# A change to a kernel

A Trainium2 kernel in raw Bass. Each change is traced through the code before it is run; then its result is given, and at the end why.

## The inputs

From the reference program:

~~~python
D_MODEL = 1024
BATCH = 1
SEQ = 512
DEPTH = 2
DEC_BATCH = 8
DEC_SEQ = 1
PAST_LEN = 2048
PAGE_SIZE = 128
N_META = 16
N_HEADS = 8
HEAD_DIM = 64
N_KV_HEADS = 4
GROUP = N_HEADS // N_KV_HEADS
ROT_DIM = HEAD_DIM // 4
ROPE_THETA = 500000.0
ATT_W = N_HEADS * HEAD_DIM
KV_W = N_KV_HEADS * HEAD_DIM
N_IDX_HEADS = 8
IDX_DIM = 64
IDX_ROT_DIM = IDX_DIM // 4
IDX_W_SCALE = (N_IDX_HEADS * IDX_DIM) ** -0.5
TOPK_MAX = 256
QBLOCK = 128
N_REC_HEADS = 4
REC_KEY_DIM = 128
REC_VAL_DIM = 128
REC_W = N_REC_HEADS * REC_KEY_DIM
REC_V = N_REC_HEADS * REC_VAL_DIM
REC_CHUNK = 64
D_FF = -(-8 * D_MODEL // (3 * 256)) * 256
EPS = 1e-6
SPLIT_SIZES = (ATT_W, KV_W, KV_W, N_IDX_HEADS * IDX_DIM, IDX_DIM, N_IDX_HEADS,
               REC_W, REC_W, REC_V, REC_V, D_MODEL, D_MODEL)
D_IN = sum(SPLIT_SIZES)
kernel_name = "meta_dsa_hgrn2_gated_hybrid_step"
_drawn_inputs = setup_inputs
def setup_inputs(seed: int = 0) -> dict:
    key = jax.random.key(seed)
    ks = jax.random.split(key, 24)
    f32 = jnp.float32
    n_pages = PAST_LEN // PAGE_SIZE
    n_pool = (DEC_BATCH * n_pages * 5) // 4
    def nrm(k, shape, scale):
        return jax.random.normal(k, shape, f32) * scale
    def gain(k, shape):
        return 1.0 + 0.01 * jax.random.normal(k, shape, f32)
    page_table = jax.random.permutation(ks[7], n_pool)[:DEC_BATCH * n_pages].reshape(DEC_BATCH, n_pages).astype(jnp.int32)
    return {
        "x_prompt": nrm(ks[0], (BATCH, SEQ, D_MODEL), 1.0),
        "x_sample": nrm(ks[1], (DEC_BATCH, DEC_SEQ, D_MODEL), 1.0),
        "cache_k": nrm(ks[2], (DEPTH, n_pool, PAGE_SIZE, N_KV_HEADS, HEAD_DIM), 1.0),
        "cache_v": nrm(ks[3], (DEPTH, n_pool, PAGE_SIZE, N_KV_HEADS, HEAD_DIM), 1.0),
        "cache_idx_k": nrm(ks[4], (DEPTH, n_pool, PAGE_SIZE, IDX_DIM), 1.0),
        "state_rec": nrm(ks[5], (DEPTH, DEC_BATCH, N_REC_HEADS, REC_KEY_DIM, REC_VAL_DIM), 0.5),
        "page_table": page_table,
        "meta_tokens": nrm(ks[6], (N_META, D_MODEL), 1.0),
        "w_in": nrm(ks[8], (DEPTH, D_MODEL, D_IN), D_MODEL ** -0.5),
        "norm_mix": gain(ks[9], (DEPTH, D_MODEL)),
        "q_norm": gain(ks[10], (DEPTH, HEAD_DIM)),
        "k_norm": gain(ks[11], (DEPTH, HEAD_DIM)),
        "lb_raw": nrm(ks[12], (DEPTH, REC_W), 0.1),
        "rec_norm": gain(ks[13], (DEPTH, REC_VAL_DIM)),
        "w_pa": nrm(ks[14], (DEPTH, ATT_W, D_MODEL), ATT_W ** -0.5),
        "w_pb": nrm(ks[15], (DEPTH, REC_V, D_MODEL), REC_V ** -0.5),
        "w_o": nrm(ks[16], (DEPTH, D_MODEL, D_MODEL), D_MODEL ** -0.5),
        "norm_ffn": gain(ks[17], (DEPTH, D_MODEL)),
        "w_gu": nrm(ks[18], (DEPTH, D_MODEL, 2 * D_FF), D_MODEL ** -0.5),
        "w_down": nrm(ks[19], (DEPTH, D_FF, D_MODEL), D_FF ** -0.5),
    }
def setup_inputs(seed=0):
    import zlib
    import numpy as np
    out = dict(_drawn_inputs(seed))
    spreads = {}
    factors = {'norm_mix': 4.014, 'q_norm': 8.0, 'k_norm': 5.218, 'rec_norm': 8.0, 'norm_ffn': 4.936}
    for name, (base, spread) in spreads.items():
        noise = np.random.default_rng([zlib.crc32(name.encode()), seed]).standard_normal(out[name].shape)
        drawn = base * np.exp(spread * noise) if base else spread * noise
        out[name] = __import__('jax').numpy.asarray(drawn.astype(out[name].dtype))
    for name, factor in factors.items():
        out[name] = (out[name] * factor).astype(out[name].dtype)
    return out
~~~

## The kernel

This version passes the check below. Parts that the changes do not touch are left out, as marked.

~~~python
def constants():
    import numpy as np
    P, T, TP = 128, 536, 528
    parts, where, at = [], {}, 0
    def add(name, a):
        nonlocal at
        full = np.zeros((P, a.shape[1]), np.float32)
        full[: a.shape[0]] = a
        where[name] = (at, a.shape[0], a.shape[1])
        parts.append(full)
        at += a.shape[1]
    i = np.arange(P)
# ... lines 13 to 16 left out
    for base in (0, 64):
# ... lines 18 to 48 left out
    for lev in range(7):
# ... lines 50 to 54 left out
def build(nc, t, out):
# ... lines 56 to 61 left out
    P = 128
    DEPTH, DM, DFF = 2, 1024, 2816
    NP, NB = 512, 8
    META = 16
    TP = NP + META
    T = TP + NB
    HT = T // 2
    KT = DM // P
# ... lines 70 to 74 left out
    TILES = [(128 * j, min(128, TP - 128 * j)) for j in range(5)]
# ... lines 76 to 79 left out
    HALVES = [64, 32, 16, 8, 4, 2, 1]
# ... lines 81 to 93 left out
    items = ["norm1"] + [("rope", n) for n in (12, 8, 9, 10, 11)]
    items += ["sample_w", "swapped_i", ("sumsq", 4), "index_weights", ("sumsq", 5), ("rope", 4), "new_key_dots",
              ("key_turn", 0)]
    for r in range(8):
        if r < 7:
            items.append(("key_turn", r + 1))
        items += [("key_dots", r)] + IN_ROUND.get(r, [])
    items += ["sample_v"] + [("tokens", j) for j in range(5)]
    items += ["new_score"]
    items += [("dots", j, h) for j in range(1, 5) for h in range(8)]
    items += ["ties", "starts"]
    BEHIND = {7: ["new_flag", ("slots", 0), ("slots", 1)], 8: [("slots", 2), ("slots", 3)], 13: [("sel_turn", 0)],
              14: [("sel_dots", 0), ("sel_turn", 1)], 15: [("sel_dots", 1), ("sel_turn", 2)],
              16: [("sel_dots", 2), ("sel_turn", 3)], 17: [("sel_dots", 3)], 18: ["sel_rows"], 20: ["sel_probs"],
              21: ["sel_pv"], 22: ["sel_swap"]}
    for n in sorted(BEHIND):
        items += BEHIND[n]
    for n in range(4):
# ... lines 112 to 120 stand in the diff
    items += ["rec_sums"] + [("rec_spread", h) for h in range(4)]
    items += ["norm2"]
    if len(items) % 2:
        items.append("none")
    ITEM = {name: n for n, name in enumerate(items)}
    ITEMS = len(items)
    csts, where = t["constants"], t["where"]
    ctx = ExitStack()
    with ctx:
        def sb(name, shape, dt=f32):
            return ctx.enter_context(nc.sbuf_tensor(name, shape, dt))
# ... lines 132 to 138 stand in the diff
        cst = sb("cst", [P, t["resident"]])
        level_mask = sb("level_mask", [P, 8, P], u8)
        params = sb("params", [P, DEPTH + 1, 27])
        par = sb("par", [P, 27])
        mix_gain = sb("mix_gain", [P, KT])
# ... lines 144 to 159 left out
        new_score = sb("new_score", [NB, 1])
# ... lines 161 to 164 left out
        flag = sb("flag", [NB, 1])
        row_base = sb("row_base", [P, 1])
        s_tok = sb("s_tok", [NB, 328])
        w_tok = sb("w_tok", [P, 5, 8])
        w_page = sb("w_page", [P, 8, 8])
        w_new = sb("w_new", [NB, 8, 8])
        swapped = sb("swapped", [P, 8, NB])
        q_idx = sb("q_idx", [P, P])
        q_sel = sb("q_sel", [P, 2, NB, 8])
        sc_page = sb("sc_page", [P, P + 1])
        new_tmp = sb("new_tmp", [NB, 64])
        sel_s = sb("sel_s", [P, 2, 64])
        sel_p = sb("sel_p", [64, 260])
        sel_c = sb("sel_c", [64, 4])
        sel_new = sb("sel_new", [64, 8])
        sel_pT = sb("sel_pT", [P, 192])
# ... lines 181 to 187 stand in the diff
                n *= d
            n *= 1 if dt == u8 else 4
            assert offset + n <= size, (name, offset + n, size)
            return nc.alloc_sbuf_tensor_at(name, shape, dt, offset=base + offset)
        TB = T * 4
        A = place("proj_att", [P, 13, T], 0)
        PB0 = 29248
        B = place("proj_rec", [P, 16, T], PB0)
# ... lines 196 to 198 left out
        o = PB0 + 16 * TB
        tok = place("tok", [P, 5, 584], o); o_tok = o; o += 5 * 584 * 4
        k_dup = place("k_dup", [P, 2, T], o); o += 2 * TB
        sc = place("sc", [P, 1680], o); o_sc = o; o += 1680 * 4
        ki_dup = place("ki_dup", [P, T], o); o_ss = o; o += TB
# ... lines 204 to 206 left out
        rnorm = place("rnorm", [P, T], o_ss + TB)
        k_sel = place("k_sel", [P, 16, 256], 6 * TB)
        v_sel = place("v_sel", [P, 16, 256], o_v)
        o_p = 6 * TB
# ... lines 211 to 217 left out
        slot_b = place("slot_b", [P, NB, 2, P], o_p + 6 * 544 + 2048)
        slot_x = place("slot_x", [P, 2, 2, 136], o_v)
        E = place("E", [P, 2, TP], o_ss)
        pT = place("pT", [P, 2, 5, P], o_ss + 2 * TP * 4)
        sel_turned = [place("sel_turned", [P, 512], o_ss)[:, :], state[:, :, :].rearrange("p a b -> p (a b)")]
        sq = place("sq", [P, 2, T], o_v)
        std = place("std", [P, T], o_v + 2 * TB)
        tmp = place("tmp", [P, 2, T], o_v + 3 * TB)
        rope = place("rope", [P, 2, T], o_v + 5 * TB)
        relu = place("relu", [P, 2, TP], o_v + 5 * TB)
# ... lines 228 to 234 stand in the diff
        rec_hl = place("rec_hl", [P, 2, 4, T], o_tok + 8 * TB, f32r)
        v_tok = place("v_tok", [P, 5, 512], o_tok + 8 * TB)
        decayed = place("decayed", [P, 2, 512], o_tok + 8 * TB + 10240)
        v_s = place("v_s", [NB, 512], o_tok + 8 * TB + 14336)
        k_s = place("k_s", [NB, 512], 8 * TB + 4 * TP * 4)
        o_A = o_tok + 16 * TB
        Asc = place("Asc", [P, 4, 512], o_A)
        Atail = place("Atail", [16, 4, 16], o_A + 8192)
        v_blk = place("v_blk", [NB, NB, P], o_A + 8448)
        merged = place("merged", [P, 2, KT, T], 0, f32r)
        att_f = place("att_f", [P, KT, T], KT * TB)
        gate_dram = nc.dram_tensor("gate_scratch", [KT, P, 2, T], f32)
        mix = place("mix", [P, 2, T], 18 * TB)
        hidden = place("hidden", [P, 2, 12, T], 0, f32r)
        silu = place("silu", [P, T], 24 * TB)
        act_f = place("act_f", [P, T], 25 * TB)
        x_rows = place("x_rows", [P, 5, DM], 0)
        y_rows = place("y_rows", [P, 2, DM], 12 * TB)
        level_f = place("level_f", [P, 8, P], 12 * TB)
        acc = [ctx.enter_context(nc.psum_tensor(f"acc{i}", [P, 2, 512], f32)) for i in range(2)]
        work = [ctx.enter_context(nc.psum_tensor(f"work{i}", [P, 1024], f32)) for i in range(2)]
        def gate_in(which, k):
            return normed[:, which, k, :].bitcast(f32)
# ... lines 258 to 274 left out
        S = {n: sem(n) for n in (
            "vector_order scalar_order gpsimd_order loads_ready x_landed x_ready par_ready squares squares_used "
            "normed_hi normed_lo square_sum rec_acted gate_acted silu_done up_scaled qk_squares qk_normed roped dup_landed ki_dup_landed rope_landed "
            "page_rows_ready pages_gathered0 pages_gathered1 index_done dots_done topk bounds_exp x_turned "
            "weights_ready count_ready count_done list_part mask_counts slots_ready flag_ready "
            "masks_ready setup rows_ready k_gathered0 k_gathered1 k_gathered2 k_gathered3 v_gathered row_mask exps probs att_hi att_lo q_sel_ready "
# ... lines 281 to 286 left out
        def wait(eng, name, L, per, n):
            eng.wait_ge(S[name], L * per + n)
        def hold(eng):
            eng.sem_inc(S["held"], 1)
        def slot_of(item):
            return ITEM[item] % 2
        def wait_filled(eng, L, item):
            eng.wait_ge(filled[ITEM[item] % 2], L * (ITEMS // 2) + ITEM[item] // 2 + 1)
            return work[ITEM[item] % 2][:, :]
# ... lines 296 to 320 left out
        def _(sync):
# ... lines 322 to 343 left out
            for l in range(DEPTH):
# ... lines 345 to 348 left out
                for at, src in ((16, t["q_norm"][l]), (17, t["k_norm"][l])):
                    for half in range(2):
                        sync.dma_start(params[64 * half:64 * half + 64, l, at:at + 1],
                                       src.rearrange("(p o) -> p o", o=1)).then_inc(S["loads_ready"], 16)
            with sync.Fori(0, DEPTH) as L:
                def load(u, q, slot, src, kt):
# ... lines 355 to 358 left out
                    sync.dma_start(raw[slot][:, 0:kt, :], src).then_inc(raw_ready[slot], 16)
# ... lines 360 to 364 left out
                for n, tile in enumerate(A_TILES):
# ... lines 366 to 373 left out
                    for i in range(4):
                        load(UC + g * 4 + i, UC // 4 + g, i,
                             cols(t["w_in"], g * 256 + 3656 + (i % 2) * 1024 + (i // 2) * P), KT)
                def load_merge(n):
# ... lines 378 to 389 stand in the diff
                hold(sync)
                kp, vp, kip, ksm, vsm, kism = out[2], out[3], out[4], out[6], out[7], out[8]
                for dst, lo, n in ((kp, 0, 256), (vp, 256, 256), (kip, 512, 64)):
                    d = dst[ds(L, 1), 0, :, :].rearrange("l t c -> (l t) c")
# ... lines 394 to 399 left out
                for h in range(4):
                    if h < 2:
                        wait(sync, "k_decayed", L, 1, 1)
                        hold(sync)
                        wait_filled(sync, L, "k_sample")
                        hold(sync)
                    else:
                        sync.wait_ge(S["s0_stored"], L * 64 + 16 * (h - 1))
                        hold(sync)
                        wait_filled(sync, L, ("rec_sample", h - 2))
                        hold(sync)
# ... lines 411 to 416 stand in the diff
                wait(sync, "state_ready", L, 20, 20)
                sync.dma_start(out[5][ds(L, 1), 0, :, :, :].rearrange("l h k v -> k (l h) v"), state[:, :, :])\
                    .then_inc(S["state_stored"], 16)
                hold(sync)
# ... lines 421 to 438 left out
            for j, (r0, n) in enumerate(TILES_ALL):
# ... lines 440 to 453 left out
        def _(pool):
            pool.wait_ge(S["par_ready"], 1)
            with pool.Fori(0, DEPTH) as L:
                def rest(u, slot, kt):
                    s = slot % 2
                    pool.wait_ge(hi_done, L * UNITS + u + 5)
                    pool.tensor_tensor(w_lo[s][:, 0:kt, :], raw[slot][:, 0:kt, :], w_hi[s][:, 0:kt, :].bitcast(f32),
                                       ALU.subtract).then_inc(lo_done, 1)
# ... lines 462 to 511 left out
                def gather(part):
                    src, dst, done = ((t["cache_k"], k_sel, f"k_gathered{part % 4}"),
# ... lines 514 to 528 left out
                pool.memset(Asc[:, :, :], 0.0).then_inc(S["scores_cleared"], 1)
                pool.memset(Atail[:, :, :], 0.0).then_inc(S["scores_cleared"], 1)
# ... lines 531 to 544 left out
        def _(pe):
            ident = C("ident")
            def transpose(dst, src):
                k = src.shape[0]
                return pe.transpose(dst, src, ident[0:k, 0:k])
# ... lines 550 to 558 left out
            with pe.Fori(0, DEPTH) as L:
                def begin(item):
                    pe.wait_ge(drained[slot_of(item)], L * (ITEMS // 2) + ITEM[item] // 2 + 1)
                    return work[slot_of(item)][:, :]
                def finish(mm, item):
                    mm.then_inc(filled[slot_of(item)], 1)
# ... lines 565 to 693 left out
                for j in range(1, 5):
                    r0, n = TILES[j]
# ... lines 696 to 799 left out
                def qk(h, j):
                    r0, n = TILES[j]
# ... lines 802 to 805 left out
                    kv, p0 = h // 2, 64 * (h % 2)
# ... lines 807 to 812 left out
                def turn(h, j):
                    r0, n = TILES[j]
# ... lines 815 to 822 left out
                def pv(n2, j):
                    r0, n = TILES[j]
                    ps = begin(("pv", n2, j))
# ... lines 826 to 832 left out
                    finish(mm, ("pv", n2, j))
# ... lines 834 to 843 left out
                            qk(2 * nn + 1, nj)
                        turn(2 * n2, j)
                        turn(2 * n2 + 1, j)
                        pv(n2, j)
# ... lines 848 to 881 stand in the diff
                    if h == 0:
                        wait_drained(pe, L, "k_sample")
                    wait(pe, "v_blk_ready", L, 4, h + 1)
                    for half in range(2):
                        mm = pe.matmul(ps[:, half * 512:(half + 1) * 512], k_s[:, h * P:(h + 1) * P],
                                       v_blk[:, half * 4:half * 4 + 4, :], start=True, stop=True)
                    finish(mm, ("rank1", h))
                def rec_sample(h):
                    ps = begin(("rec_sample", h))
                    wait(pe, "s0_ready", L, 32, 8 * h + 8)
                    for b in range(NB):
                        mm = pe.matmul(ps[:, b:b + 1], s0[:, h % 2, b, :], B[:, h, TP + b:TP + b + 1], start=True, stop=True)
                    finish(mm, ("rec_sample", h))
                for c in range(5):
                    r0, n = TILES[c]
                    ps = begin(("decayed", c))
                    wait(pe, "k_decayed", L, 1, 1)
                    for h in range(4):
                        mm = transpose(ps[0:n, h * P:(h + 1) * P], X1[:, h, r0:r0 + n])
                    finish(mm, ("decayed", c))
                    ps = begin(("rec_out", c))
                    wait(pe, "q_decayed", L, 1, 1)
                    wait(pe, "state_ready", L, 20, 4 * c) if c else wait(pe, "forget", L, 9, 9)
                    for h in range(4):
                        a = Asc[:, h, c * P:(c + 1) * P] if c < 4 else Atail[:, h, :]
# ... lines 907 to 919 left out
                wait(pe, "att_hi", L, 4, 4)
                wait(pe, "att_lo", L, 4, 4)
# ... lines 922 to 982 left out
        def _(act):
# ... lines 984 to 987 left out
            def gain_hi(k, gain):
                act.activation(normed[:, 0, k, :], x[:, k, :], ACT.Copy, scale=gain).then_inc(S["normed_hi"], 1)
# ... lines 990 to 997 left out
            act.activation(lb_tmp[:, 2:4, :], lb_tmp[:, 0:2, :], ACT.Exp).then_inc(S["bounds_exp"], 1)
# ... lines 999 to 1003 left out
            with act.Fori(0, DEPTH) as L:
                so = Order(act, S["scalar_order"], L, SCA)
                def drain_to(dst, item, func=ACT.Copy, src=None, **kw):
                    ps = wait_filled(act, L, item)
                    act.activation(dst, ps if src is None else src, func, **kw).then_inc(drained[slot_of(item)], 1)
                def root(item):
                    drain_to(halves(rnorm[:, :]), item, ACT.Sqrt, pair(work[slot_of(item)]), scale=1.0 / DM, bias=eps[:, 0:1])
# ... lines 1011 to 1024 left out
                def qk_square(m):
# ... lines 1026 to 1029 left out
                    act.activation(sq[:, m % 2, :], A[:, order[m], :], ACT.Square).then_inc(S["qk_squares"], 1)
                def head_root(m):
# ... lines 1032 to 1034 left out
                    drain_to(halves(std[:, :]), ("sumsq", n), ACT.Sqrt, pair(work[slot_of(("sumsq", n))]),
                             scale=1.0 / 64, bias=eps[:, 0:1])
                def key_turn(r):
                    if r >= 2:
                        wait_filled(act, L, ("key_dots", r - 2))
                    drain_to(idx_turned[:, r % 2, :], ("key_turn", r))
                def key_dots(r):
                    if r >= 2:
                        wait(act, "index_done", L, 9, r)
                    drain_to(idx_relu[:, r % 2, :], ("key_dots", r), ACT.Relu)
# ... lines 1045 to 1049 left out
                drain_to(s_tok[:, 256:328], "sample_w", src=work[slot_of("sample_w")][0:NB, 0:72])
                wait(act, "roped", L, 11, 1)
                act.dma_start(ki_dup[64:128, :], A[0:64, 12, :]).then_inc(S["ki_dup_landed"], 16)
                split_front(9)
                drain_to(swapped[:, 4:8, :].rearrange("p a b -> p (a b)"), "swapped_i",
                         src=work[slot_of("swapped_i")][:, 0:32])
# ... lines 1056 to 1059 left out
                drain_to(new_tmp[:, :], "new_key_dots", ACT.Relu, work[slot_of("new_key_dots")][0:NB, 0:64])
                key_turn(0)
                for r in range(8):
# ... lines 1063 to 1071 left out
                    for step in IN_ROUND.get(r, ()):
                        if step == "swapped_q":
                            drain_to(swapped[:, 0:4, :].rearrange("p a b -> p (a b)"), "swapped_q",
                                     src=work[slot_of("swapped_q")][:, 0:32])
# ... lines 1076 to 1081 left out
                    if r == 5:
                        wait(act, "roped", L, 11, 7)
                        for m in range(2):
                            act.dma_start(k_dup[0:64, m, :], A[64:128, 4 + m, :]).then_inc(S["dup_landed"], 16)
                            act.dma_start(k_dup[64:128, m, :], A[0:64, 4 + m, :]).then_inc(S["dup_landed"], 16)
                act.drain().then_inc(hi_done, 3)
                drain_to(s_tok[:, 0:256], "sample_v", src=work[slot_of("sample_v")][0:NB, 0:256])
                for j, (r0, n) in enumerate(TILES_ALL):
                    drain_to(tok[0:n, j, :], ("tokens", j), src=work[slot_of(("tokens", j))][0:n, 0:584])
# ... lines 1091 to 1099 left out
                for j in range(1, 5):
                    n = TILES[j][1]
                    for h in range(8):
# ... lines 1103 to 1106 left out
                        drain_to(relu_buf(m, n, w), ("dots", j, h), ACT.Relu, work[slot_of(("dots", j, h))][0:n, 0:w])
                        if m >= 4 and m % 4 == 0:
                            rec_unit(m // 4 - 1)
                def sel_turn(r):
# ... lines 1111 to 1116 left out
                    act.activation(sel_turned[1], ps[:, 512:1024], ACT.Copy).then_inc(drained[slot_of(("sel_turn", r))], 1)
# ... lines 1118 to 1146 left out
                for n2 in range(4):
                    for j in range(5):
                        n, w = TILES[j][1], WIDTH[j]
                        for s in range(2):
                            e = n2 * 10 + j * 2 + s
                            wait(act, "row_mask", L, 40, e + 1)
                            act.activation(E[0:n, s, 0:w], E[0:n, s, 0:w], ACT.Exp, bias=row_st[0:n, s, 1:2],
                                           accum_out=row_st[0:n, s, 2:3]).then_inc(S["exps"], 1)
                        for s in range(2):
                            h = 2 * n2 + s
                            ps = wait_filled(act, L, ("turn", h, j))
                            if j < 4:
                                act.activation(pT[:, s, 0:j + 1, 0:n], ps[:, 0:(j + 1) * P].rearrange("p (c t) -> p c t", t=P),
                                               ACT.Copy).then_inc(drained[slot_of(("turn", h, j))], 1)
                            else:
                                so(act.activation(pT[:, s, 0:4, 0:n], ps[:, 0:512].rearrange("p (c t) -> p c t", t=P)[:, :, 0:n],
                                                  ACT.Copy))
                                act.activation(pT[0:16, s, 4, 0:n], ps[0:16, 512:512 + n], ACT.Copy)\
                                    .then_inc(drained[slot_of(("turn", h, j))], 1)
                        r0 = TILES[j][0]
                        drain_to(A[:, n2, r0:r0 + n], ("pv", n2, j), src=work[slot_of(("pv", n2, j))][:, 0:n])
                for h in range(4):
                    wait(act, "forget", L, 9, 2 * h + 2)
                    act.activation(B[:, 4 + h, 0:TP], B[:, 4 + h, 0:TP], ACT.Ln).then_inc(S["log_forget"], 1)
                for n in range(4):
                    if n == 0:
                        wait_drained(act, L, ("pv", 3, 3))
                        hold(act)
                        wait_drained(act, L, ("pv", 3, 4))
                        hold(act)
# ... lines 1177 to 1204 stand in the diff
                    drain_to(decayed[0:n, c % 2, :], ("decayed", c), src=work[slot_of(("decayed", c))][0:n, 0:512])
                    ps = work[slot_of(("rec_out", c))][:, 0:512].rearrange("p (h t) -> p h t", t=P)[:, :, 0:n]
                    drain_to(B[:, 8:12, r0:r0 + n], ("rec_out", c), src=ps)
                    if c:
                        drain_to(B[:, 7 + c, TP:T], ("rec_sample", c - 1), src=work[slot_of(("rec_sample", c - 1))][:, 0:NB])
                wait_drained(act, L, ("rec_sample", 3))
                wait_drained(act, L, ("rec_sample", 2))
                def rec_square(h):
                    if h >= 2:
                        wait(act, "rec_squares_used", L, 2, h - 1)
                    act.activation(sq[:, h % 2, :], B[:, 8 + h, :], ACT.Square).then_inc(S["rec_squares"], 1)
# ... lines 1216 to 1220 left out
                drain_to(halves(std[:, :]), "rec_sums", ACT.Sqrt, pair(work[slot_of("rec_sums")]), scale=1.0 / P,
# ... lines 1222 to 1224 left out
                for h in range(4):
                    wait(act, "rec_f", L, 4, h + 1)
                    act.activation(rec_hl[:, 0, h, :], B[:, 8 + h, :], ACT.Copy).then_inc(S["rec_hi"], 1)
# ... lines 1228 to 1271 left out
            for j, (r0, n) in enumerate(TILES_ALL):
# ... lines 1273 to 1277 left out
                act.activation(y_rows[0:n, j % 2, :], work[j % 2][0:n, :], ACT.Copy).then_inc(S["y_ready"], 1)
# ... lines 1279 to 1281 left out
        def _(vec):
# ... lines 1283 to 1296 left out
            for l in range(2):
                TT(lb_tmp[:, l, :], raws[:, l, :], lb_tmp[:, 4, :], ALU.subtract).then_inc(S["setup"], 1)
# ... lines 1299 to 1308 left out
            TT(params[:, 0, 19:23], lb_tmp[:, 0, :], lb_tmp[:, 0, :], ALU.subtract).then_inc(S["setup"], 1)
            TT(lb_tmp[:, 4, :], lb_tmp[:, 0, :], lb_tmp[:, 1, :], ALU.add).then_inc(S["setup"], 1)
            vec.wait_ge(S["setup"], 12)
            TT(params[:, 1, 19:23], lb_tmp[:, 4, :], lb_tmp[:, 0, :], ALU.subtract).then_inc(S["setup"], 1)
# ... lines 1313 to 1336 left out
            with vec.Fori(0, DEPTH) as L:
                vo = Order(vec, S["vector_order"], L, VEC)
                def drain_ins(ins, item):
                    ins.then_inc(drained[slot_of(item)], 1)
# ... lines 1341 to 1365 left out
                def rope_tile(n):
# ... lines 1367 to 1371 left out
                    drain_ins(TT(halves(tmp[0:rows, m % 2, :]), pair(ps)[0:rows], halves(rope[0:rows, 1, :]), ALU.mult),
                              ("rope", n))
                def qk_norm(n):
# ... lines 1375 to 1378 left out
                    STT(A[:, n, :], A[:, n, :], gain, std[:, :], ALU.mult, ALU.mult).then_inc(S["qk_normed"], 1)
                def key_score(r):
# ... lines 1381 to 1385 left out
                    vec.tensor_reduce(sc_page[:, r * 16:r * 16 + 16], buf, AX.X, ALU.add).then_inc(S["index_done"], 1)
# ... lines 1387 to 1405 left out
                drain_ins(STT(w_page[:, :, :], ps[:, 0:8].unsqueeze(1).broadcast_to((P, 8, 8)), IDX_SCALE,
# ... lines 1407 to 1419 left out
                vec.tensor_reduce(new_score[:, :], new_tmp[:, :], AX.X, ALU.add).then_inc(S["index_done"], 1)
# ... lines 1421 to 1439 left out
                for p0 in (0, 64):
                    s = p0 // 64
                    for side in range(2):
                        src = (A if side == s else swapped)[p0:p0 + 64]
                        src = src[:, s:4:2, TP:T] if side == s else src[:, s:4:2, :]
# ... lines 1445 to 1458 left out
                drain_ins(TT(sc_page[:, P:P + 1], ps[:, 0:1], C("not_last"), ALU.add), "new_score")
# ... lines 1460 to 1489 left out
                for j in range(1, 5):
# ... lines 1491 to 1508 left out
                    r0 = TILES[j][0]
# ... lines 1510 to 1516 left out
                vec.tensor_reduce(counts[:, 0:1], above[:, :], AX.X, ALU.add).then_inc(S["mask_counts"], 1)
                vec.tensor_reduce(counts[:, 1:2], equal[:, :], AX.X, ALU.add).then_inc(S["mask_counts"], 1)
# ... lines 1519 to 1526 left out
                drain_ins(TT(ties_left[:, :], ties_left[:, :], ps[:, 3:4], ALU.subtract), "ties")
# ... lines 1528 to 1532 left out
                vec.tensor_reduce(counts[:, 0:1], above[:, :], AX.X, ALU.add).then_inc(S["mask_counts"], 1)
# ... lines 1534 to 1551 left out
                drain_ins(vec.tensor_copy(lists[:, 136:137], ps[:, 0:1]), "starts")
# ... lines 1553 to 1562 left out
                for half in range(2):
                    TT(slot_b[:, :, half, :], slot_o[:, half:half + 1, :].broadcast_to((P, NB, P)),
                       C("page_row").unsqueeze(2).broadcast_to((P, NB, P)), ALU.mult).then_inc(S["slots_ready"], 1)
                hold(vec)
                next_part()
                def new_flag():
                    ps = wait_filled(vec, L, "new_flag")
                    drain_ins(vec.tensor_copy(flag[:, :], ps[0:NB, 0:1]), "new_flag")
                def pick(r):
# ... lines 1572 to 1579 left out
                    drain_ins(TT(slot_x[:, :, :, :], slot_x[:, :, :, :], got[:, :, :, 0:136], ALU.mult), ("slots", r))
# ... lines 1581 to 1593 left out
                def sel_dots(r):
                    ps = wait_filled(vec, L, ("sel_dots", r))
                    dst = sel_s[:, :, :].rearrange("p a (b c) -> p (a b) c", c=8)[:, 4 * r:4 * r + 4, :]
                    drain_ins(TT(dst, ps[:, 0:32].rearrange("p (a c) -> p a c", c=8),
# ... lines 1598 to 1604 left out
                def sel_rows():
# ... lines 1606 to 1608 left out
                    drain_ins(vec.tensor_copy(sel_p[:, 0:256], ps[0:64, 0:256]), "sel_rows")
# ... lines 1610 to 1626 left out
                def sel_probs():
                    ps = wait_filled(vec, L, "sel_probs")
                    vo(vec.tensor_copy(sel_pT[:, 0:128], ps[:, 0:128]))
                    drain_ins(vec.tensor_copy(sel_pT[0:NB, 128:192], ps[0:NB, 128:192]), "sel_probs")
                def sel_pv():
                    ps = wait_filled(vec, L, "sel_pv")
                    drain_ins(vec.tensor_copy(sel_o[:, :, :, :].rearrange("p a b c -> p (a b c)"), ps[:, 0:64]), "sel_pv")
                    wait_drained(vec, L, "sel_pv")
                def sel_swap():
                    ps = wait_filled(vec, L, "sel_swap")
                    pso = ps[:, 0:64].rearrange("p (a b c) -> p a b c", a=2, b=NB)
                    for s in range(2):
                        for side in range(2):
                            src = (sel_o[:, :, :, :] if side == s else pso)[64 * side:64 * side + 64, :, :, 2 * s + side]
                            vec.tensor_copy(A[64 * side:64 * side + 64, s:4:2, TP:T], src).then_inc(S["att_ready"], 1)
                    vec.drain().then_inc(drained[slot_of("sel_swap")], 1)
# ... lines 1643 to 1713 left out
                for h in range(4):
                    TS(B[:, 4 + h, :], B[:, 4 + h, :], par[:, 23 + h:24 + h], par[:, 19 + h:20 + h], ALU.mult, ALU.add)\
                        .then_inc(S["forget"], 1)
                    wait(vec, "forget", L, 9, 2 * h + 1)
                    TS(K[:, h, :], B[:, 4 + h, :], -1.0, 1.0, ALU.mult, ALU.add).then_inc(S["forget"], 1)
                vec.wait_ge(S["state_stored"], L * 16 + 16)
                vec.memset(state[:, :, :], 0.0).then_inc(S["forget"], 1)
                for h in range(4):
                    wait(vec, "log_forget", L, 4, h + 1)
                    for r0, n in TILES:
                        lf = B[:, 4 + h, r0:r0 + n]
                        vec.tensor_tensor_scan(lf, C("ones")[:, 0:n], lf, 0.0, ALU.mult, ALU.add)\
# ... lines 1726 to 1776 stand in the diff
                        .then_inc(S["v_blk_ready"], 1)
                wait_drained(vec, L, "v_sample")
                make_v_blk(0)
                for c in range(5):
# ... lines 1781 to 1786 left out
                    vec.drain().then_inc(drained[slot_of(("state", c))], 1)
                    if c < 4:
                        ps = wait_filled(vec, L, ("rank1", c))
                        vec.wait_ge(S[f"s0_landed{c % 2}"], L * 32 + 16 * (c // 2) + 16)
                        for b in range(NB):
                            STT(s0[:, c % 2, b, :], s0[:, c % 2, b, :], B[:, 4 + c, TP + b:TP + b + 1],
                                ps[:, b * P:(b + 1) * P], ALU.mult, ALU.add).then_inc(S["s0_ready"], 1)
                        vec.drain().then_inc(drained[slot_of(("rank1", c))], 1)
# ... lines 1795 to 1812 left out
                for h in range(4):
# ... lines 1814 to 1816 left out
                    vec.drain().then_inc(drained[slot_of(("rec_spread", h))], 1)
# ... lines 1818 to 1917 left out
~~~

## The check

Each version is built for the chip and then run in the instruction-level simulator with its race detector on. The run must end, and the outputs must be finite and agree with the reference within bounds. A version can fail by a data race, a semaphore race, a deadlock, NaN or inf, wrong values, a read of memory that it has not written, or a refusal by the build. The simulator fills memory that was never written with NaN and refuses most reads of bytes that still belong to an earlier tile. The race detector takes semaphore waits and drains, with what follows from them, as order. Queue order serves between TensorE's matmuls and transposes, except in the row-tile case below; on another engine it does not order a compute instruction's write after an earlier compute instruction's read, whatever the distance. It also counts as data races, when nothing orders them, two engines on one PSUM bank and 32-partition quadrant, reads included; two matmuls from different row tiles of one tiling mode into one bank and quadrant; and two Pool instructions in which different Q7 cores both read or both write the same 16 partitions, the cores being counted from each operand's start partition. A wait on an engine's compute instruction covers its earlier compute instructions. Most reads of SBUF or PSUM bytes last written under another tensor's name are refused, padding included.

## Change 1, to the kernel above

~~~diff
--- before.py
+++ after.py
@@ -112,9 +112,11 @@
         for j in range(5):
             items += [("turn", 2 * n, j), ("turn", 2 * n + 1, j), ("pv", n, j)]
     LEVELS = [7, 0, 1, 2, 3, 4, 5, 6]
-    turns = [("v_turn", c) for c in range(5)] + ["v_sample", "k_sample"]
+    TURNS = {0: [("v_turn", 0), ("v_turn", 1), ("v_turn", 2)], 1: [("v_turn", 3)], 2: [("v_turn", 4)], 3: ["v_sample"],
+             4: ["k_sample"]}
     for n, lev in enumerate(LEVELS):
-        items += [("level", lev, 0), ("level", lev, 1)] + ([("level_tail", lev)] if lev >= 3 else []) + turns[n:n + 1]
+        items += [("level", 7, 0), ("level", 7, 1)] if lev == 7 else [("level", lev)]
+        items += ([("level_tail", lev)] if lev >= 3 else []) + TURNS.get(n, [])
     for c in range(5):
         items += [("decayed", c), ("rec_out", c), ("state", c)]
         items += ([("rank1", c)] if c < 4 else []) + ([("rec_sample", c - 1)] if c else [])
@@ -132,7 +134,6 @@
         def sem(name):
             return ctx.enter_context(nc.semaphore(name))
         x = sb("x", [P, KT, T])
-        normed = sb("normed", [P, 2, KT, T], f32r)
         raw = [sb(f"raw{i}", [P, 8, P]) for i in range(4)]
         w_hi = [sb(f"w_hi{i}", [P, 8, P], f32r) for i in range(2)]
         w_lo = [sb(f"w_lo{i}", [P, 8, P], f32r) for i in range(2)]
@@ -181,7 +182,10 @@
         sel_o = sb("sel_o", [P, 2, NB, 4])
         row_st = sb("row_st", [P, 2, 4])
         base = (nc.sbuf_base + 63) // 64 * 64
+        base_n = base
+        base += 2 * KT * T * 4
         size = nc.sbuf_usable_end - base
+        normed = nc.alloc_sbuf_tensor_at("normed", [P, 2, KT, T], f32r, offset=base_n)
         def place(name, shape, offset, dt=f32):
             n = 1
             for d in shape[1:]:
@@ -228,7 +232,8 @@
         X1 = place("X1", [P, 4, TP], 0)
         K = place("K", [P, 4, T], 4 * TB)
         X0 = place("X0", [P, 4, TP], 8 * TB)
-        X = [X0, X1]
+        X2 = nc.alloc_sbuf_tensor_at("X2", [P, 4, TP], f32, offset=base_n + KT * TB)
+        X = [X0, X1, X2]
         s0 = place("s0", [P, 2, NB, P], 4 * TB)
         gate_out = place("gate_out", [P, 2, T], o_ss + 2 * TB)
         att_hl = place("att_hl", [P, 2, 4, T], o_tok, f32r)
@@ -378,12 +383,13 @@
                     load(UP + n, UP // 4 + n // 4, n % 4, cols(t["w_pb"] if n >= KT else t["w_pa"], n % KT * P, 0, 4), 4)
                 for n in range(4):
                     load_merge(n)
+                def gate_return(e):
+                    sync.dma_start(normed[:, e, :, :].bitcast(f32), gate_dram[:, :, e, :].rearrange("g p t -> p g t"))\
+                        .then_inc(S[f"gate_back{e}"], 16)
                 for e in range(2):
                     sync.wait_ge(S[f"gate_spilled{e}"], L * 128 + 128)
                 hold(sync)
-                for e in range(2):
-                    sync.dma_start(normed[:, e, :, :].bitcast(f32), gate_dram[:, :, e, :].rearrange("g p t -> p g t"))\
-                        .then_inc(S[f"gate_back{e}"], 16)
+                gate_return(0)
                 wait_drained(sync, L, ("tokens", 4))
                 hold(sync)
                 wait_drained(sync, L, ("tokens", 3))
@@ -411,6 +417,10 @@
                     sync.dma_start(s0[:, h % 2, :, :],
                                    t["state_rec"][ds(L, 1), :, h, :, :].rearrange("l b k v -> k (l b) v"))\
                         .then_inc(S[f"s0_landed{h % 2}"], 16)
+                    if h == 1:
+                        wait(sync, "q_decayed", L, 1, 1)
+                        hold(sync)
+                        gate_return(1)
                     if h >= 1:
                         store_state(sync, L, h - 1)
                 store_state(sync, L, 3)
@@ -848,34 +858,41 @@
                 for place_no, lev in enumerate(LEVELS):
                     if lev < 7:
                         wait(pe, "lev_ready", L, 14, 2 * lev + 2)
-                        left = right = X[lev % 2]
+                        hold(pe)
+                        left = right = X[lev % 3]
+                        ps, hs = begin(("level", lev)), HALVES[lev]
+                        for m in range(16):
+                            h, c = m // 4, m % 4
+                            late = right[:, h, c * P:(c + 1) * P].rearrange("p (b t) -> p b t", t=2 * hs)[:, :, hs:]
+                            mm = pe.matmul(ps[:, m * 64:(m + 1) * 64].rearrange("p (b t) -> p b t", t=hs),
+                                           left[:, h, c * P:(c + 1) * P], late, start=True, stop=True)
+                        finish(mm, ("level", lev))
                     else:
                         wait(pe, "forget", L, 9, 8)
                         left, right = K, B
-                    for hp in range(2):
-                        ps = begin(("level", lev, hp))
-                        for m in range(8):
-                            h, c = 2 * hp + m // 4, m % 4
-                            mm = pe.matmul(ps[:, m * P:(m + 1) * P], left[:, h, c * P:(c + 1) * P],
-                                           right[:, h, c * P:(c + 1) * P], start=True, stop=True)
-                        finish(mm, ("level", lev, hp))
+                        for hp in range(2):
+                            ps = begin(("level", lev, hp))
+                            for m in range(8):
+                                h, c = 2 * hp + m // 4, m % 4
+                                mm = pe.matmul(ps[:, m * P:(m + 1) * P], left[:, h, c * P:(c + 1) * P],
+                                               right[:, h, c * P:(c + 1) * P], start=True, stop=True)
+                            finish(mm, ("level", lev, hp))
                     if lev >= 3:
                         ps = begin(("level_tail", lev))
                         for h in range(4):
                             mm = pe.matmul(ps[0:16, h * 16:h * 16 + 16], left[:, h, 512:528], right[:, h, 512:528],
                                            start=True, stop=True)
                         finish(mm, ("level_tail", lev))
-                    if place_no < 5:
-                        r0, n = TILES[place_no]
-                        ps = begin(("v_turn", place_no))
-                        for h in range(4):
-                            mm = transpose(ps[0:n, h * P:(h + 1) * P], B[:, 8 + h, r0:r0 + n])
-                        finish(mm, ("v_turn", place_no))
-                    elif place_no < 7:
-                        name, src = (("v_sample", B[:, 8:12, TP:T]), ("k_sample", K[:, :, TP:T]))[place_no - 5]
+                    for name in TURNS.get(place_no, ()):
                         ps = begin(name)
-                        for h in range(4):
-                            mm = transpose(ps[0:NB, h * P:(h + 1) * P], src[:, h, :])
+                        if name[0] == "v_turn":
+                            r0, n = TILES[name[1]]
+                            for h in range(4):
+                                mm = transpose(ps[0:n, h * P:(h + 1) * P], B[:, 8 + h, r0:r0 + n])
+                        else:
+                            src = B[:, 8:12, TP:T] if name == "v_sample" else K[:, :, TP:T]
+                            for h in range(4):
+                                mm = transpose(ps[0:NB, h * P:(h + 1) * P], src[:, h, :])
                         finish(mm, name)
                 def rank1(h):
                     ps = begin(("rank1", h))
@@ -1177,28 +1194,33 @@
                     wait(act, "att_ready", L, 4, 4)
                     act.wait_ge(S["tok_stored"], L * 144 + 144)
                     act.activation(att_hl[:, 0, n, :], A[:, n, :], ACT.Copy).then_inc(S["att_hi"], 1)
+                def v_drain(c):
+                    n = TILES[c][1]
+                    drain_to(v_tok[0:n, c, :], ("v_turn", c), src=work[slot_of(("v_turn", c))][0:n, 0:512])
                 for lev, hs in enumerate(HALVES):
                     w = 512 if hs >= 16 else TP
+                    if lev == 0:
+                        for c in range(3):
+                            v_drain(c)
                     wait(act, "lev_diff", L, 14, 2 * lev + 2)
-                    act.activation(X[lev % 2][:, :, 0:w], X[lev % 2][:, :, 0:w], ACT.Exp).then_inc(S["lev_exp"], 1)
-                    if lev < 5:
-                        n = TILES[lev][1]
-                        drain_to(v_tok[0:n, lev, :], ("v_turn", lev), src=work[slot_of(("v_turn", lev))][0:n, 0:512])
-                    elif lev == 5:
+                    act.activation(X[lev % 3][:, :, 0:w], X[lev % 3][:, :, 0:w], ACT.Exp).then_inc(S["lev_exp"], 1)
+                    if lev in (1, 2):
+                        v_drain(lev + 2)
+                    elif lev == 3:
                         drain_to(v_s[:, :], "v_sample", src=work[slot_of("v_sample")][0:NB, 0:512])
-                    else:
+                    elif lev == 4:
                         drain_to(k_s[:, :], "k_sample", src=work[slot_of("k_sample")][0:NB, 0:512])
                 wait(act, "decay_sum", L, 20, 20)
-                wait_filled(act, L, ("level_tail", 5))
+                wait_filled(act, L, ("level_tail", 4))
                 so(act.activation(last_decay[:, :, 0:4], B[:, 4:8, 0:512].rearrange("p h (c t) -> p h c t", t=P)[:, :, :, P - 1],
                                   ACT.Exp))
                 so(act.activation(last_decay[:, :, 4:5], B[:, 4:8, TP - 1:TP], ACT.Exp))
-                act.activation(X1[:, :, :], B[:, 4:8, 0:TP], ACT.Exp).then_inc(S["decay_last"], 1)
-                wait(act, "q_decayed", L, 1, 1)
                 for c, (r0, n) in enumerate(TILES):
                     for h in range(4):
                         act.activation(X1[:, h, r0:r0 + n], B[:, 4 + h, r0:r0 + n], ACT.Exp, scale=-1.0,
                                        bias=B[:, 4 + h, r0 + n - 1:r0 + n]).then_inc(S["k_exp"], 1)
+                wait_filled(act, L, ("level_tail", 5))
+                act.activation(X2[:, :, :], B[:, 4:8, 0:TP], ACT.Exp).then_inc(S["decay_last"], 1)
                 for c, (r0, n) in enumerate(TILES):
                     if c >= 2:
                         wait_filled(act, L, ("state", c - 2))
@@ -1726,51 +1748,68 @@
                             .then_inc(S["decay_sum"], 1)
                 wait(vec, "decay_sum", L, 20, 20)
                 vo.settle()
-                def level_scores(lev, hp):
-                    ps = wait_filled(vec, L, ("level", lev, hp))
+                def diagonal(hp):
+                    ps = wait_filled(vec, L, ("level", 7, hp))
                     hold(vec)
                     drain_ins(vec.copy_predicated(
                         Asc[:, 2 * hp:2 * hp + 2, :].rearrange("p h (c t) -> p (h c) t", t=P),
-                        level_mask[:, lev:lev + 1, :].broadcast_to((P, 8, P)),
-                        ps[:, :].rearrange("p (c t) -> p c t", t=P)), ("level", lev, hp))
-                    if hp == 1 and lev >= 3:
-                        ps = wait_filled(vec, L, ("level_tail", lev))
-                        hold(vec)
-                        drain_ins(vec.copy_predicated(Atail[:, :, :], level_mask[0:16, lev:lev + 1, 0:16].broadcast_to((16, 4, 16)),
-                                                      ps[0:16, 0:64].rearrange("p (h t) -> p h t", t=16)),
-                                  ("level_tail", lev))
-                for lev, hs in enumerate(HALVES):
-                    w = 512 if hs >= 16 else TP
-                    xv = X[lev % 2][:, :, 0:w].rearrange("p h (b c) -> p h b c", c=2 * hs)
-                    if lev == 1:
-                        wait(vec, "att_lo", L, 4, 4)
-                        hold(vec)
-                    bv = B[:, 4:8, 0:w].rearrange("p h (b c) -> p h b c", c=2 * hs)
-                    qv = B[:, 0:4, 0:w].rearrange("p h (b c) -> p h b c", c=2 * hs)
-                    kv = K[:, :, 0:w].rearrange("p h (b c) -> p h b c", c=2 * hs)
+                        level_mask[:, 7:8, :].broadcast_to((P, 8, P)),
+                        ps[:, :].rearrange("p (c t) -> p c t", t=P)), ("level", 7, hp))
+                def tail_scores(lev):
+                    ps = wait_filled(vec, L, ("level_tail", lev))
+                    hold(vec)
+                    drain_ins(vec.copy_predicated(Atail[:, :, :], level_mask[0:16, lev:lev + 1, 0:16].broadcast_to((16, 4, 16)),
+                                                  ps[0:16, 0:64].rearrange("p (h t) -> p h t", t=16)),
+                              ("level_tail", lev))
+                def level_scores(lev):
+                    hs = HALVES[lev]
+                    ps = wait_filled(vec, L, ("level", lev))
+                    hold(vec)
+                    late = level_mask[:, lev, :].rearrange("p (b t) -> p b t", t=2 * hs)[:, :, hs:]
+                    drain_ins(vec.copy_predicated(
+                        Asc[:, :, :].rearrange("p h (c b t) -> p (h c) b t", c=4, t=2 * hs)[:, :, :, hs:],
+                        late.unsqueeze(1).broadcast_to((P, 16, 64 // hs, hs)),
+                        ps[:, :].rearrange("p (m b t) -> p m b t", m=16, t=hs)), ("level", lev))
+                    if lev >= 3:
+                        tail_scores(lev)
+                def level_views(lev):
+                    hs, w = HALVES[lev], (512 if HALVES[lev] >= 16 else TP)
+                    return [src[:, :, 0:w].rearrange("p h (b c) -> p h b c", c=2 * hs)
+                            for src in (X[lev % 3], B[:, 4:8, :], B[:, 0:4, :], K)] + [hs, w]
+                def level_diff(lev):
+                    xv, bv, qv, kv, hs, w = level_views(lev)
                     mid = bv[:, :, :, hs - 1:hs].broadcast_to((P, 4, w // (2 * hs), hs))
                     TT(xv[:, :, :, hs:], bv[:, :, :, hs:], mid, ALU.subtract).then_inc(S["lev_diff"], 1)
                     TT(xv[:, :, :, 0:hs], mid, bv[:, :, :, 0:hs], ALU.subtract).then_inc(S["lev_diff"], 1)
-                    if lev >= 1:
-                        level_scores(lev - 1, 0)
-                    else:
-                        for n in range(4):
-                            wait(vec, "att_hi", L, 4, n + 1)
-                            TT(att_hl[:, 1, n, :], A[:, n, :], att_hl[:, 0, n, :].bitcast(f32), ALU.subtract)\
-                                .then_inc(S["att_lo"], 1)
-                        wait(vec, "scores_cleared", L, 2, 2)
-                        level_scores(7, 0)
+                def level_product(lev):
+                    xv, bv, qv, kv, hs, w = level_views(lev)
                     wait(vec, "lev_exp", L, 7, lev + 1)
                     TT(xv[:, :, :, hs:], xv[:, :, :, hs:], qv[:, :, :, hs:], ALU.mult).then_inc(S["lev_ready"], 1)
                     TT(xv[:, :, :, 0:hs], xv[:, :, :, 0:hs], kv[:, :, :, 0:hs], ALU.mult).then_inc(S["lev_ready"], 1)
-                    level_scores(lev - 1 if lev else 7, 1)
+                level_diff(0)
+                for n in range(4):
+                    wait(vec, "att_hi", L, 4, n + 1)
+                    TT(att_hl[:, 1, n, :], A[:, n, :], att_hl[:, 0, n, :].bitcast(f32), ALU.subtract)\
+                        .then_inc(S["att_lo"], 1)
+                wait(vec, "att_lo", L, 4, 4)
+                hold(vec)
+                level_diff(1)
+                wait(vec, "scores_cleared", L, 2, 2)
+                diagonal(0)
+                level_product(0)
+                diagonal(1)
+                tail_scores(7)
+                for lev in range(1, 7):
+                    if lev < 6:
+                        level_diff(lev + 1)
+                    level_product(lev)
+                    level_scores(lev - 1)
                 wait(vec, "lev_ready", L, 14, 14)
-                wait(vec, "decay_last", L, 1, 1)
-                TT(B[:, 0:4, 0:TP], X1[:, :, :], B[:, 0:4, 0:TP], ALU.mult).then_inc(S["q_decayed"], 1)
-                level_scores(6, 0)
-                level_scores(6, 1)
                 wait(vec, "k_exp", L, 20, 20)
                 TT(X1[:, :, :], X1[:, :, :], K[:, :, 0:TP], ALU.mult).then_inc(S["k_decayed"], 1)
+                level_scores(6)
+                wait(vec, "decay_last", L, 1, 1)
+                TT(B[:, 0:4, 0:TP], X2[:, :, :], B[:, 0:4, 0:TP], ALU.mult).then_inc(S["q_decayed"], 1)
                 def make_v_blk(h):
                     TT(v_blk[:, :, :], v_s[:, h * P:(h + 1) * P].unsqueeze(1).broadcast_to((NB, NB, P)),
                        C("ident")[0:8, 0:8].unsqueeze(2).broadcast_to((NB, NB, P)), ALU.mult)\
~~~

### Trace

1. The diff, in order.
 - Item list: levels 0 to 6 become one item each, level 7 keeps two; `TURNS` puts v_turn 0, 1, 2 after level 7's tail, then v_turn 3, v_turn 4, v_sample, k_sample.
 - `normed` moves to a fixed address `base_n`; `base` rises by the same size.
 - `X2` is laid over `normed`'s second half; `X` becomes three buffers.
 - Sync: `gate_return(1)` moves behind `q_decayed`.
 - PE: level matmuls produce only late columns, 16 of 64 columns; turns follow `TURNS`.
 - ACT: `v_drain(0..2)` stand before level 0's Exp; k_exp precedes decay_last, which now writes X2.
 - Vector: diagonal, tail, level and product helpers with a new order.

2. Item order against PE order. The list gives level(7,0), level(7,1), level_tail 7, v_turn 0, v_turn 1, v_turn 2, level 0, v_turn 3, level 1, v_turn 4, and so on. PE with `LEVELS` starting at 7 issues the two halves, the tail, then `TURNS.get(0)`: the same sequence. `name[0] == "v_turn"` holds for tuples and fails for the strings, whose first letter is "v" or "k". The orders agree.

3. The level matmul's shape. For hs = 64, `late` is one block of 64 columns; for hs = 16, four blocks of 16; for hs = 1, 64 blocks of 1. Each makes 64 output columns, and 16 x 64 = 1024 fp32 fills `work`. Column offset m*64 never crosses a 512-column bank. Level 7's operands (K left, B right) put keys on partitions and queries on columns, so the late columns are those the mask can select. The Asc view gives 16 x 64/hs x hs, equal to the mask and to ps. This agrees.

4. X2's bytes. `base_n + KT * TB` is normed[:, 1]; X2 takes 4*528*4 = 8448 bytes of 17152. Could level_diff(2) overwrite `normed` while gate matmuls still read it? Vector waits `att_lo` 4, which follows `att_hi`; ACT's att_hi waits `tok_stored`, whose DMAs sync issues behind `gate_spilled0` and `gate_spilled1`. The gates are therefore finished. Afterwards `gate_return(1)` waits `q_decayed`, whose instruction is the last reader of X2. Closed.

5. Rotation of X. `level_diff(lev + 1)` in trip lev writes X[(lev+1)%3], last used by level lev-2. Trip lev=2 writes X0; trip 1 ended with `level_scores(0)`, which waits for level 0's fill. Trip 5 writes X0 for level 6; trip 4 did `level_scores(3)` with its tail. ACT's k_exp writes X1 after level_tail 4 is filled, the last PE read of X1. Closed.

6. Slots of `work`. Call level(7,0) item a, with slot s = a % 2 and the other slot s'. Then a+1 = level(7,1) in s'; a+2 = level_tail 7 in s; a+3 = v_turn 0 in s'; a+4 = v_turn 1 in s; a+5 = v_turn 2 in s'; a+6 = level 0 in s.
 `begin` waits `drained[slot_of(item)]` for `L * (ITEMS // 2) + ITEM[item] // 2 + 1`. Item 0 already needs a value of 1, so the slot starts with one credit, and each later item needs every earlier item of its slot drained. Thus v_turn 0 needs level(7,1) drained. The initialising line is left out, but a second credit would let PE overwrite an undrained slot throughout the kernel.

7. Who drains level(7,1)? On Vector the printed order is:
 `diagonal(0)`
 `level_product(0)`
 `diagonal(1)`
 `tail_scores(7)`.
 `diagonal(1)` is the drain of level(7,1). In front of it, `level_product(0)` begins with `wait(vec, "lev_exp", L, 7, lev + 1)`, so in layer 0 it needs lev_exp >= 1.

8. Who raises lev_exp to 1? Only ACT's level Exp in the loop over `HALVES`. At lev = 0 the text reads:
 `if lev == 0:` / `for c in range(3):` / `v_drain(c)`
 and only then `wait(act, "lev_diff", ...)` and the Exp with `.then_inc(S["lev_exp"], 1)`. `v_drain(0)` goes through `drain_to`, whose first act is `wait_filled(act, L, item)` for v_turn 0.
 ACT's queue is strict FIFO by the Trainium skill's PSUM page, and the wait precedes the Exp in ACT's own stream, so the Exp cannot pass it.

9. Does another path fill v_turn 0? Run layer 0 with real waits. PE fills a (level 7,0) and a+1 (level 7,1). Vector does level_diff(0), the four att_lo subtractions, level_diff(1), then diagonal(0), which drains a. PE begins a+2, the tail, in slot s and fills it. PE then reaches `begin(("v_turn", 0))` for a+3 in slot s' and waits for a+1's drain.
 Vector stands at lev_exp >= 1 with lev_exp = 0. ACT has issued the att_hi copies and stands at v_turn 0's fill, which PE has not produced. PE waits for Vector's diagonal(1), Vector for ACT's Exp, ACT for PE. No fourth engine increments `lev_exp`, or drains level(7,1).

10. Was the cycle in the old order? There ACT did level 0's Exp first and drained v_turn 0 afterwards, so level_product released level_scores(7,1), whose drain let PE go on. The cycle is created by moving v_drain ahead of the Exp while `diagonal(1)` stays behind `level_product(0)`. Splitting the turns as three after one tail does not help: v_turn 0 already sits two places behind level(7,1).

11. Remaining places, briefly. v_tok's bytes overlap E and pT, but v_turn's fill follows every pv on PE. The sync wait on q_decayed precedes only gate_return(1), store_state and the loads for h >= 2; q_decayed does not need those. Item parity shifts, 28 items becoming 21, so padding with "none" may change; its handling is in lines left out, and nothing rests on it.

12. Weighing. The circular wait of step 9 needs no timing: it is met in layer 0 on every schedule, before any output is stored from the recurrent half. No race or wrong value found precedes it. The forecast is that the run stops with PE, ACT and Vector waiting on one another.

Verdict before the run: it deadlocks (chance of passing: 3 in 100).

### Result

The version deadlocked.

~~~text
DeadlockException: Deadlock detected!
simulate(): machine quiescent with 26 timeline(s) still parked — deadlock:
  core 0 I-12981: parked on SemWait { wait: SyncWait { sync_type: semaphore, id: 179, ant_name: Some("lev_exp"), wait_mode: sem_ge_reg, wait_value: None, wait_reg: Some("DVE_tmp_12978") }, receive_overhead_ns: 7 }
  core 0 I-1569: parked on SemWait { wait: SyncWait { sync_type: semaphore, id: 104, ant_name: Some("hi_done"), wait_mode: sem_ge_reg, wait_value: None, wait_reg: Some("Pool_tmp_1566") }, receive_overhead_ns: 35 }
  core 0 I-529: parked on SemWait { wait: SyncWait { sync_type: semaphore, id: 184, ant_name: Some("k_decayed"), wait_mode: sem_ge_reg, wait_value: None, wait_reg: Some("SP_tmp_526") }, receive_overhead_ns: 0 }
  core 0 I-5882: parked on SemWait { wait: SyncWait { sync_type: semaphore, id: 111, ant_name: Some("drained0"), wait_mode: sem_ge_reg, wait_value: None, wait_reg: Some("PE_tmp_5879") }, receive_overhead_ns: 29 }
[cut]
~~~

## Trying a fix

Step 9 found it: I-12981 is Vector on `lev_exp`, I-5882 PE on `drained0`; I-529 on `k_decayed` waits downstream. The list is cut before any ACT entry. With Vector's new order kept, level 0's Exp must precede `v_drain(0)`; moving those drains suffices.

~~~diff
--- before.py
+++ after.py
@@ -1200,10 +1200,10 @@
                 for lev, hs in enumerate(HALVES):
                     w = 512 if hs >= 16 else TP
+                    wait(act, "lev_diff", L, 14, 2 * lev + 2)
+                    act.activation(X[lev % 3][:, :, 0:w], X[lev % 3][:, :, 0:w], ACT.Exp).then_inc(S["lev_exp"], 1)
                     if lev == 0:
                         for c in range(3):
                             v_drain(c)
-                    wait(act, "lev_diff", L, 14, 2 * lev + 2)
-                    act.activation(X[lev % 3][:, :, 0:w], X[lev % 3][:, :, 0:w], ACT.Exp).then_inc(S["lev_exp"], 1)
-                    if lev in (1, 2):
+                    elif lev in (1, 2):
                         v_drain(lev + 2)
                     elif lev == 3:
~~~

Exp 0 needs only `level_diff(0)`, so `level_product(0)`, `diagonal(1)` and `tail_scores(7)` can run and free both slots for v_turn 0 and 1. Draining v_turn 0 frees v_turn 2. Exp 1 follows these drains, but `diagonal(1)` does not need it. Later turns show no similar cycle. The main risk is a hidden race in the new X2 overlay or the delayed `gate_return(1)`, whose consumers are left out. Chance of passing: 83 in 100.

The patched version passed the check.

The run confirms that putting Exp 0 ahead of the three drains opens the circle; the patched version was not run on a chip. It cures the fault and gives up only the early place of `v_drain(0..2)`. "Exp 0 needs only `level_diff(0)`" holds for its printed wait; in ACT's stream the att_hi copies, with their waits, stand in front too. No race showed in the X2 overlay or `gate_return(1)`.

## Why change 1 failed

The rule comes from the code: an item's slot must be drained before PE fills it again, so a wait for a fill must not hold back what the slot's previous drain needs. The Trainium skill adds that ScalarE and VectorE queues are strict FIFO, so a chip would hang too.

The trace in hindsight. The verdict was right. Steps 7 to 9 decided it. One remark is false but decides nothing: step 11 says that the sync wait on q_decayed precedes only gate_return(1), store_state and the loads for h >= 2, while in sync's stream it also precedes the wait on `state_ready` and the store of `state`, which q_decayed does not need either. The recounts hold: 28 items become 21, X2 takes 4*528*4 = 8448 bytes of a 17152-byte half, and v_turn 0 is a+3 against a+1 for level (7, 1). Step 6 inferred one starting credit per slot, the initialising line being left out; the PE wait on `drained0` fits that. Step 4 rests partly on left-out store lines. The patched version passing supports steps 3 to 5 for the simulator, since it leaves the late columns, X2 and the X rotation unchanged; nothing about the chip follows.

To carry over. When a wait for a fill is moved ahead of another instruction on its engine and slots are reused, follow the awaited item's slot back to its earlier items and check that none of their drains needs, directly or through another engine, an instruction now placed behind that wait.
